# A change to a kernel

A Trainium2 kernel in raw Bass for eight cores. Each change is traced through the code before it is run; then its result is given, and at the end why.

## The inputs

From the reference program:

~~~python
D_MODEL = 1024
BATCH = 16
SEQ = 256
DEPTH = 2
DEC_BATCH = 2
DEC_SEQ = 2048
PAST_LEN = 512
GRID_W = 64
ROPE_THETA = 10000.0
NORM_EPS = 1e-6
Q_BLOCK = 128
WINDOW = 128
NEG_INF = -1e30
HEAD_DIM = 64
N_HEADS_A = 8
N_KV_A = 2
N_HEADS_B = 8
Q_LORA = 384
KV_LORA = 256
QK_NOPE = 64
QK_ROPE = 32
V_DIM_B = 64
N_HEADS_C = 16
N_KV_C = 2
D_FF = 2816
CONV_W = 3
N_EVEN = (DEPTH + 1) // 2
N_ODD = DEPTH // 2
IN_E = N_HEADS_A * HEAD_DIM + 2 * N_KV_A * HEAD_DIM + Q_LORA + KV_LORA + QK_ROPE
SPLIT_E = [N_HEADS_A * HEAD_DIM,
           N_HEADS_A * HEAD_DIM + N_KV_A * HEAD_DIM,
           N_HEADS_A * HEAD_DIM + 2 * N_KV_A * HEAD_DIM,
           N_HEADS_A * HEAD_DIM + 2 * N_KV_A * HEAD_DIM + Q_LORA,
           N_HEADS_A * HEAD_DIM + 2 * N_KV_A * HEAD_DIM + Q_LORA + KV_LORA]
MIX_E = N_HEADS_A * HEAD_DIM + N_HEADS_B * V_DIM_B
IN_O = N_HEADS_C * HEAD_DIM + 2 * N_KV_C * HEAD_DIM
MIX_O = N_HEADS_C * HEAD_DIM
def setup_inputs(seed: int = 0) -> dict:
    key = jax.random.key(seed)
    ks = jax.random.split(key, 32)
    def nrm(k, shape, scale=1.0):
        return jax.random.normal(k, shape, jnp.float32) * scale
    def gain(k, shape):
        return 1.0 + 0.1 * jax.random.normal(k, shape, jnp.float32)
    return {
        'x_prompt': nrm(ks[0], (BATCH, SEQ, D_MODEL)),
        'x_sample': nrm(ks[1], (DEC_BATCH, DEC_SEQ, D_MODEL)),
        'cache_a_k': nrm(ks[2], (DEC_BATCH, N_EVEN, PAST_LEN, N_KV_A, HEAD_DIM)),
        'cache_a_v': nrm(ks[3], (DEC_BATCH, N_EVEN, PAST_LEN, N_KV_A, HEAD_DIM)),
        'cache_b_ckv': nrm(ks[4], (DEC_BATCH, N_EVEN, PAST_LEN, KV_LORA)),
        'cache_b_kpe': nrm(ks[5], (DEC_BATCH, N_EVEN, PAST_LEN, QK_ROPE)),
        'cache_c_k': nrm(ks[6], (DEC_BATCH, N_ODD, PAST_LEN, N_KV_C, HEAD_DIM)),
        'cache_c_v': nrm(ks[7], (DEC_BATCH, N_ODD, PAST_LEN, N_KV_C, HEAD_DIM)),
        'c': nrm(ks[8], (DEC_BATCH, D_MODEL)),
        'c_ctx': nrm(ks[9], (D_MODEL,)),
        'w_mod': nrm(ks[10], (DEPTH, D_MODEL, 6 * D_MODEL), 0.5 * D_MODEL ** -0.5),
        'b_mod': nrm(ks[11], (DEPTH, 6 * D_MODEL), 0.01),
        'g_mix_norm': gain(ks[12], (DEPTH, D_MODEL)),
        'g_ffn_norm': gain(ks[13], (DEPTH, D_MODEL)),
        'w_in_e': nrm(ks[14], (N_EVEN, D_MODEL, IN_E), D_MODEL ** -0.5),
        'g_qnorm_a': gain(ks[15], (N_EVEN, HEAD_DIM)),
        'g_knorm_a': gain(ks[16], (N_EVEN, HEAD_DIM)),
        'g_cq_b': gain(ks[17], (N_EVEN, Q_LORA)),
        'w_uq_b': nrm(ks[18], (N_EVEN, Q_LORA, N_HEADS_B * (QK_NOPE + QK_ROPE)), Q_LORA ** -0.5),
        'g_ckv_b': gain(ks[19], (N_EVEN, KV_LORA)),
        'w_ukv_b': nrm(ks[20], (N_EVEN, KV_LORA, N_HEADS_B * (QK_NOPE + V_DIM_B)), KV_LORA ** -0.5),
        'w_out_e': nrm(ks[21], (N_EVEN, MIX_E, D_MODEL), MIX_E ** -0.5),
        'w_in_o': nrm(ks[22], (N_ODD, D_MODEL, IN_O), D_MODEL ** -0.5),
        'sink_c': nrm(ks[23], (N_ODD, N_HEADS_C)),
        'w_out_o': nrm(ks[24], (N_ODD, MIX_O, D_MODEL), MIX_O ** -0.5),
        'w_up': nrm(ks[25], (DEPTH, D_MODEL, 2 * D_FF), D_MODEL ** -0.5),
        'conv_w': nrm(ks[26], (DEPTH, CONV_W, D_FF), CONV_W ** -0.5),
        'conv_b': nrm(ks[27], (DEPTH, D_FF), 0.01),
        'w_down': nrm(ks[28], (DEPTH, D_FF, D_MODEL), D_FF ** -0.5),
        'g_final': gain(ks[29], (D_MODEL,)),
    }
~~~

## The kernel

This version passes the check below. Parts that the changes do not touch are left out, as marked.

~~~python
import itertools
import numpy as np
from contextlib import ExitStack
import concourse.bass as bass
import concourse.mybir as mybir
from concourse.bass_utils import run_bass_kernel_spmd
F32 = mybir.dt.float32
BF16 = mybir.dt.bfloat16
AF = mybir.ActivationFunctionType
ALU = mybir.AluOpType
AX = mybir.AxisListType
EPS = 1e-6
NCORES = 8
TP = 512
SEQ = 256
HALO = 130
TS = 512 + 2 * HALO
Q1OFF = 129
TQ1 = 514
# ... lines 20 to 24 left out
NCTX = 512
# ... lines 26 to 29 left out
NJ = 22
SC_A = 64 ** -0.5
SC_B = 96 ** -0.5
SC_C = 64 ** -0.5
def cdiv(a, b):
    return (a + b - 1) // b
def nchunks(T, maxn=512):
# ... lines 37 to 39 left out
def ttiles(T, tsz=128):
# ... lines 41 to 45 left out
        self.sem = sem
        self.n = 0
        self.b = 0
    def one(self):
        self.n += 1
        return 1
    def dma(self):
        self.n += 16
        return 16
class Hold:
    def __init__(self, b, before, full, at, empty, done):
        self.b, self.before, self.full, self.at, self.empty, self.done = b, before, full, at, empty, done
# ... lines 58 to 62 left out
    def alloc(self, name, dims, dt):
        nbytes = cdiv(int(np.prod(dims)) * (4 if dt == F32 else 2), 64) * 64
        for i, (a, b) in enumerate(self.free_list):
            if b - a >= nbytes:
                self.free_list[i:i + 1] = [(a + nbytes, b)] if b - a > nbytes else []
                self.live[name] = (a, a + nbytes)
                return self.nc.alloc_sbuf_tensor_at(name, [128] + list(dims), dt, offset=a)
        raise RuntimeError("no room for %s (%d): %s, live %s" % (name, nbytes, self.free_list, sorted((a, n) for n, (a, b) in self.live.items())))
    def free(self, *names):
        for name in names:
            self.free_list.append(self.live.pop(name))
        self.free_list.sort()
        out = []
        for a, b in self.free_list:
            if out and out[-1][1] == a:
                out[-1] = (out[-1][0], b)
            else:
                out.append((a, b))
        self.free_list = out
# ... lines 82 to 104 left out
    off = 0
# ... lines 106 to 125 left out
def build_program():
    nc = bass.Bass("TRN2", target_bir_lowering=False)
    T, V, A, G, Y = nc.tensor, nc.vector, nc.scalar, nc.gpsimd, nc.sync
# ... lines 129 to 155 left out
    d_wdn = din("w_down_r", [2, 8, 128, NJ, 128])
# ... lines 157 to 165 left out
    with st:
        sigs = {}
        def sig(name):
            sigs[name] = Sig(st.enter_context(nc.semaphore(name)))
            return sigs[name]
        mem = Mem(nc, cdiv(nc.sbuf_base, 64) * 64, 16512 + 212800)
        ps = st.enter_context(nc.psum_tensor("ps", [128, 8, 512], F32))
        banks = [ps[:, i, :] for i in range(8)]
        full = [sig("full%d" % i) for i in range(8)]
        empty = [sig("empty%d" % i) for i in range(8)]
# ... lines 176 to 180 left out
        def hold(b, wide=False, readers=1, by=None, at=0, told=True):
            own = [b, b + 1] if wide else [b]
            before = [last[x] for x in own if last[x]]
            nfull[b] += told
            if by is None:
                nempty[b] += readers
                by, at = empty[b], nempty[b]
            for x in own:
                last[x] = (by.sem, at)
            return Hold(b, before, full[b].sem, nfull[b], by.sem, at)
        def room(h):
            for s_, k in h.before:
                T.wait_ge(s_, k)
# ... lines 194 to 201 left out
        ld_mask, ld_band, ld_wino, ld_wouto, ld_ctx1, ld_tab1 = (sig("ld_mask"), sig("ld_band"), sig("ld_wino"),
                                                                  sig("ld_wouto"), sig("ld_ctx1"), sig("ld_tab1"))
        st_new = sig("st_new")
        ld_up = [sig("ld_up%d" % i) for i in range(4)]
        ld_dn = [sig("ld_dn%d" % i) for i in range(2)]
        ld_dx = [sig("ld_dx%d" % i) for i in range(8)]
# ... lines 208 to 211 left out
        n_sq, n_mm, n_rs, n_mul, n_out, n_msk = (sig("n_sq"), sig("n_mm"), sig("n_rs"), sig("n_mul"),
                                                 sig("n_out"), sig("n_msk"))
        r_sq, r_mm, r_rs = sig("r_sq"), sig("r_mm"), sig("r_rs")
        rp_g, rp_done = sig("rp_g"), sig("rp_done")
        p_kb, p_cb, p_kpe, p_vb = sig("p_kb"), sig("p_cb"), sig("p_kpe"), sig("p_vb")
        s_pe, s_qb, s_kpe, s_ones = sig("s_pe"), sig("s_qb"), sig("s_kpe"), sig("s_ones")
# ... lines 218 to 225 stand in the diff
        onesb = mem.alloc("onesb", [128], BF16)
        blkb = mem.alloc("blkb", [128], BF16)
        epsb = mem.alloc("epsb", [16], F32)
        siluc = mem.alloc("siluc", [8, 2], BF16)
        esink = mem.alloc("esink", [16], F32)
        mod = [mem.alloc("mod%d" % l, [48, 2], F32) for l in range(2)]
        gm = [[mem.alloc("gm%d_%d" % (l, k), [8, 2], F32) for k in range(2)] for l in range(2)]
        xTp = mem.alloc("xTp", [8, TP], F32)
        xTs = mem.alloc("xTs", [8, TS], F32)
        wm = [mem.alloc("wm%d" % i, [8, 256], BF16) for i in range(3)]
        def cst(name, a=None, b=None):
            lo, hi = CL[name]
            return consts[:, lo:hi] if a is None else consts[:, lo + a:lo + b]
        def mod_sh(l, k, c, j):
            return mod[l][:, (0 if k == 0 else 24) + c, j:j + 1]
        def mod_gate(l, k, c, j):
            return mod[l][:, (16 if k == 0 else 40) + c, j:j + 1]
        Y.dma_start(out=consts[:], in_=d_consts).then_inc(ld_const.sem, ld_const.dma())
        Y.dma_start(out=xTp[:], in_=d_xp).then_inc(ld_xp.sem, ld_xp.dma())
        Y.dma_start(out=swap[:], in_=d_swap).then_inc(ld_swap.sem, ld_swap.dma())
# ... lines 246 to 287 left out
        A.activation(esink[:], cst("sink"), AF.Exp).then_inc(own_act.sem, own_act.one())
# ... lines 289 to 293 left out
        rs = [mem.alloc("rs%d" % i, [512], F32) for i in range(3)]
        tm = [mem.alloc("tm%d" % i, [512], F32) for i in range(3)]
# ... lines 296 to 299 left out
        class Norm:
            def __init__(self, x, n, bank=None, own=None):
                self.x, self.n = x, n
                self.bank, self.h = bank, None
                self.i = plan["norm"]
                plan["norm"] += 1
                self.slot = None if own is not None else self.i % 3
                self.rs = rs[self.slot] if own is None else own
                self.g = {}
                if bank is None:
                    self.add_parts(range(8))
            def add_parts(self, cs):
                if self.h is None:
                    self.h = hold(ring() if self.bank is None else self.bank, told=False)
                for c in cs:
                    self.g[c] = plan["part"]
                    plan["part"] += 1
        def square_part(N, c):
            g = N.g[c]
            if g >= 4:
                A.wait_ge(n_mm.sem, g - 3)
            A.activation(sqr[g % 4][:, 0:N.n], N.x(c), AF.Square).then_inc(n_sq.sem, n_sq.one())
        def sum_part(N, c):
            g = N.g[c]
            if c == 0:
                room(N.h)
            T.wait_ge(n_sq.sem, g + 1)
            T.matmul(banks[N.h.b][:, 0:N.n], onesb[:], sqr[g % 4][:, 0:N.n], start=(c == 0), stop=(c == 7)
                     ).then_inc(n_mm.sem, n_mm.one())
        def norm_rstd(N):
            n = N.n
            A.wait_ge(n_mm.sem, N.g[7] + 1)
            if N.slot in rs_users:
                A.wait_ge(n_mul.sem, rs_users[N.slot].mul_done)
            A.activation(N.rs[:, 0:n], banks[N.h.b][:, 0:n], AF.Ln, bias=epsb[:, 0:1], scale=1.0 / 1024).then_inc(N.h.empty, 1)
            A.wait_ge(N.h.empty, N.h.done)
            A.activation(N.rs[:, 0:n], N.rs[:, 0:n], AF.Exp, scale=-0.5).then_inc(n_rs.sem, n_rs.one())
            N.ready = n_rs.n
            if N.slot is not None:
                rs_users[N.slot] = N
        def norm_sums(N):
            for c in range(8):
# ... lines 342 to 359 stand in the diff
                self.tiles, self.ones, self.inv = tiles, ones, inv
                self.i0, self.j = plan["sq"], plan["rs"]
                plan["sq"] += len(tiles)
                plan["rs"] += 1
# ... lines 364 to 388 left out
        rsp = mem.alloc("rsp", [TP], F32)
# ... lines 390 to 397 left out
        G.dma_start(out=wkv[:], in_=d_wkv).then_inc(ld_wkv.sem, ld_wkv.dma())
        for k in range(3, 8):
            mod_load(k)
        G.dma_start(out=wq[:], in_=d_wq).then_inc(ld_wq.sem, ld_wq.dma())
# ... lines 402 to 405 left out
        G.dma_start(out=wukv[:], in_=d_wukv).then_inc(ld_wukv.sem, ld_wukv.dma())
        G.dma_start(out=wuq[:], in_=d_wuq).then_inc(ld_wuq.sem, ld_wuq.dma())
        for k in range(8, 11):
            mod_load(k)
        G.dma_start(out=woute[:], in_=d_woute).then_inc(ld_woe.sem, ld_woe.dma())
# ... lines 411 to 433 left out
        hpe, hv = hold(ring()), hold(ring())
# ... lines 435 to 574 left out
        def p_sync():
            Y.wait_ge(hk.empty, hk.done)
            Y.dma_start(out=o_ak, in_=kf[:]).then_inc(st_new.sem, st_new.dma())
            Y.wait_ge(hv.empty, hv.done)
            Y.dma_start(out=o_av, in_=vf[:]).then_inc(st_new.sem, st_new.dma())
            Y.wait_ge(hpe.empty, hpe.done)
            Y.dma_start(out=o_kpe, in_=kpef[0:32, :]).then_inc(st_new.sem, st_new.dma())
            Y.wait_ge(hc1.empty, hc1.done)
            Y.dma_start(out=o_ckv, in_=cf[:]).then_inc(st_new.sem, st_new.dma())
        p_tensor()
        p_scalar()
# ... lines 586 to 601 stand in the diff
                        masked[len(tiles)] = nmask
                    tiles.append((u, ti, hold(2 * (slot % 2), wide=True)))
                    slot += 1
                    if u in mods and ti == un["modt"]:
# ... lines 606 to 616 left out
            def at_tensor():
                def pv(t):
                    u, ti, h = tiles[t]
                    un = units[u]
# ... lines 621 to 628 left out
                    for q, (tt, half, v_, c0, c1, first, last_) in need.get(ti, ()):
                        nk = un["tiles"][tt][0]
                        ins = T.matmul(banks[un["acc"][half].b][:, c0:c1], v_, pt[(un["t0"] + tt) % 6][:nk, half, c0:c1], start=first, stop=last_)
                        if lastuse[tt] == q:
                            ins.then_inc(hp_pv.sem, hp_pv.one())
                for t, (u, ti, h) in enumerate(tiles):
                    un = units[u]
                    if ti == 0:
                        for s_, k in un["ready"]:
                            T.wait_ge(s_, k)
                    nk, parts = un["tiles"][ti][:2]
                    room(h)
# ... lines 641 to 646 stand in the diff
                        for k, hm in un.get("modh", ()):
                            mod_pe(k, hm)
                for t in range(max(0, len(tiles) - lag), len(tiles)):
                    pv(t)
            def at_scalar():
                def fin(u):
# ... lines 653 to 655 left out
                    A.activation(rt[u % 2][:, 0:w], rt[u % 2][:, 0:w], AF.Ln).then_inc(own_act.sem, own_act.one())
                    A.wait_ge(own_act.sem, own_act.n)
                    A.activation(rt[u % 2][:, 0:w], rt[u % 2][:, 0:w], AF.Exp, scale=-1.0).then_inc(hp_rl.sem, hp_rl.one())
                pend = []
                for t, (u, ti, h) in enumerate(tiles):
                    un = units[u]
                    nk, parts, a, b, mask = un["tiles"][ti]
                    A.wait_ge(h.full, h.at)
                    if t >= 6:
                        A.wait_ge(hp_pv.sem, base_pv + t - 5)
                    A.activation(pt[t % 6][:nk, :, a:b], ps[:nk, h.b:h.b + 2, a:b], AF.Exp, scale=un["scale"]).then_inc(h.empty, 1)
                    if recip_act and pend and t >= pend[0][1]:
# ... lines 668 to 673 stand in the diff
            def at_vector():
# ... lines 675 to 693 stand in the diff
                    a0, a1 = un["acc"]
                    o_, r_ = ot[u % 2], rt[u % 2]
                    if un.get("sink") is None:
                        V.tensor_copy(r_[0:64, 0:w], banks[a0.b][64:128, 0:w]).then_inc(a0.empty, 1)
                    else:
                        s0, s1 = un["sink"]
                        V.tensor_scalar_add(r_[0:64, 0:w], banks[a0.b][64:128, 0:w], esink[64:128, s0:s0 + 1]).then_inc(a0.empty, 1)
                    V.tensor_copy(o_[0:64, 0:w], banks[a0.b][0:64, 0:w]).then_inc(a0.empty, 1)
                    V.tensor_copy(o_[64:128, 0:w], banks[a1.b][64:128, 0:w]).then_inc(a1.empty, 1)
                    if un.get("sink") is None:
                        V.tensor_copy(r_[64:128, 0:w], banks[a1.b][0:64, 0:w]).then_inc(a1.empty, 1)
                    else:
                        V.tensor_scalar_add(r_[64:128, 0:w], banks[a1.b][0:64, 0:w], esink[0:64, s1:s1 + 1]).then_inc(a1.empty, 1)
                    V.wait_ge(a0.empty, a0.done)
                    V.wait_ge(a1.empty, a1.done)
# ... lines 709 to 719 stand in the diff
            mem.free(*["pt%d" % i for i in range(6)], "ot0", "ot1", "rt0", "rt1")
        def full_pv(ntiles, vs, w):
            return [(t, half, vs(t, half), 0, w, t == 0, t == ntiles - 1) for t in range(ntiles) for half in range(2)]
        def prompt_units(npair, q, k, v, scale, out, ready, sink=lambda m: None):
            units = []
            for m in range(npair):
                tiles = [(128, [(half, k(m, half, s_ * SEQ + kt * 128, s_ * SEQ + kt * 128 + 128), q(m, half, s_ * SEQ, s_ * SEQ + SEQ),
                                 s_ * SEQ, s_ * SEQ + SEQ) for half in range(2) for s_ in range(2)], 0, TP, None) for kt in range(2)]
                pv = [(kt, half, v(m, 2 * s_ + kt, half), s_ * SEQ, s_ * SEQ + SEQ, kt == 0, kt == 1)
# ... lines 729 to 731 left out
        OTp = mem.alloc("OTp", [8, TP], BF16)
        units = prompt_units(4, lambda m, half, a, b: Qap[64 * half:64 * half + 64, m, a:b],
                             lambda m, half, a, b: Kap[64 * half:64 * half + 64, a:b],
                             lambda m, t, half: Vap[:, t, 64 * half:64 * half + 128], SC_A, lambda m: OTp[:, m, :],
                             lambda m: [(hq[m].empty, hq[m].done), (p_kb.sem, 1), (p_vb.sem, 2)])
# ... lines 737 to 750 left out
        def add_out(work, mm, l, k, lag=2, after=None):
# ... lines 752 to 768 left out
                    V.scalar_tensor_tensor(x, banks[h.b][:, 0:n], mod_gate(l, k, m, ch["cond"]), x, ALU.mult, ALU.add
                                           ).then_inc(h.empty, 1)
# ... lines 771 to 786 left out
        def project_out(wout, landed, ready, chunks, l):
            def mm(i, m, ch, h):
                if i == 0:
                    T.wait_ge(landed.sem, landed.n)
                    for s_, k in ready:
                        T.wait_ge(s_, k)
                for kc in range(8):
                    ins = T.matmul(banks[h.b][:, 0:ch["n"]], wout[:, kc, m * 128:(m + 1) * 128], ch["OT"](kc), start=(kc == 0), stop=(kc == 7))
                ins.then_inc(h.full, 1)
            work = [(m, ch, hold(ring(5))) for m in range(8) for ch in chunks]
            add_out(work, mm, l, 0)
            return work[-1][2]
# ... lines 799 to 1132 left out
        OTs = mem.alloc("OTs", [8, TS], BF16)
# ... lines 1134 to 1136 left out
        G.dma_start(out=woute[:], in_=d_woute).then_inc(ld_woe.sem, ld_woe.dma())
        nkt = NK0 // 128
        def latent_units(q, k, v, scale, out):
            units = []
            for m in range(4):
                for (a, b) in nchunks(TS):
                    tiles = [(128, [(half, k(m, half, t), q(m, half, a, b), 0, b - a) for half in range(2)], 0, b - a, None)
# ... lines 1144 to 1147 left out
        units = latent_units(lambda m, half, a, b: QaT[64 * half:64 * half + 64, m, a:b],
                             lambda m, half, t: KaT[64 * half:64 * half + 64, t * 128:(t + 1) * 128],
                             lambda m, t, half: Va[:, t, 64 * half:64 * half + 128], SC_A, lambda m, a, b: OTs[:, m, a:b])
# ... lines 1151 to 1153 left out
        units[0]["ready"] = [(rp_done.sem, rp_done.n), (s_ones.sem, s_ones.n)]
# ... lines 1155 to 1161 left out
        wup = [mem.alloc("wup%d" % i, [8, 256], BF16) for i in range(4)]
        wdn = [mem.alloc("wdn%d" % i, [NJ, 128], BF16) for i in range(2)]
        vmask = mem.alloc("vmask", [2, HALO], F32)
        rs_users.clear()
        wm[:] = [mem.alloc("wmx%d" % i, [8, 256], BF16) for i in range(3)]
# ... lines 1167 to 1173 stand in the diff
            G.dma_start(out=wdn[q % 2][:], in_=d_wdn[l, m]).then_inc(ld_dn[q % 2].sem, ld_dn[q % 2].dma())
        for e in (G, Y):
            e.wait_ge(hp_fin.sem, hp_fin.n)
        Y.dma_start(out=vmask[:], in_=d_vmask).then_inc(ld_mask.sem, ld_mask.dma())
# ... lines 1178 to 1194 left out
        for ch in cs:
            ch["OT"] = lambda kc, a=ch["a"], b=ch["b"]: OTs[:, kc, a:b]
        out_s = project_out(woute, ld_woe, [(hp_fin.sem, hp_fin.n)], cs, 0)
        mem.free("woute2", "OTs")
# ... lines 1199 to 1205 stand in the diff
            seq += [(jj, u) for jj in range(first, NJ) for u in range(len(units))]
            base = ff_act.n
            pos = {ju: i for i, ju in enumerate(seq)}
            work, modh = [], {}
# ... lines 1210 to 1214 left out
            def taps(U):
                (g0, g1), (v0, v1) = U["g"], U["v"]
                return v0 - g0, (1 if v0 == g0 else 0), (v1 - v0 if v1 < g1 else v1 - v0 - 1)
            def up_pool():
                todo = [(lastof[jj - 4], 0, jj) for jj in range(4, NJ)] + [(i, 1, k + 3) for i, k in mods_at.items() if k + 3 < 48]
# ... lines 1220 to 1234 stand in the diff
                        for kc in range(8):
                            if u not in seen:
                                T.wait_ge(*U["ready"](kc))
                            ins = T.matmul(banks[h.b][:, 0:c1 - c0], wup[q % 4][:, kc, w0:w0 + 128], U["h"][:, kc, c0:c1],
                                           start=(kc == 0), stop=(kc == 7))
                        ins.then_inc(h.full, 1)
# ... lines 1241 to 1243 left out
            def up_scalar():
                for i in range(len(seq) + 1):
                    if i < len(seq):
                        jj, u = seq[i]
                        (v0, v1), (hg, hv), s_ = units[u]["v"], work[i], taps(units[u])[0]
                        A.wait_ge(hg.full, hg.at)
                        if i >= 4:
                            A.wait_ge(ff_act.sem, base + i - 3)
                        A.activation(ct[i % 4][:, 0:v1 - v0], banks[hg.b][:, s_:s_ + v1 - v0], AF.Identity, bias=cb[:, jj:jj + 1],
                                     scale=cw[:, jj, 1:2]).then_inc(ff_c1.sem, ff_c1.one())
                    if i >= 1:
                        v0, v1 = units[seq[i - 1][1]]["v"]
                        A.wait_ge(ff_c2.sem, base + i)
                        A.activation(ct[(i - 1) % 4][:, 0:v1 - v0], ct[(i - 1) % 4][:, 0:v1 - v0], AF.Silu
                                     ).then_inc(ff_silu.sem, ff_silu.one())
            def up_vector():
                for i in range(len(seq) + 1):
                    if i < len(seq):
                        jj, u = seq[i]
# ... lines 1263 to 1280 left out
                    if i >= 1:
                        jj, u = seq[i - 1]
                        U, hv = units[u], work[i - 1][1]
                        n = U["v"][1] - U["v"][0]
                        V.wait_ge(hv.full, hv.at)
                        V.wait_ge(ff_silu.sem, base + i)
                        V.tensor_tensor(actT[:, jj, U["off"]:U["off"] + n], ct[(i - 1) % 4][:, 0:n], banks[hv.b][:, 0:n], ALU.mult
                                        ).then_inc(ff_act.sem, ff_act.one())
# ... lines 1289 to 1295 left out
        def ffn_down(l, acted, chunks, lag=1, resident=None, after=None):
# ... lines 1297 to 1300 left out
            def dn_mm(i, m, ch, h):
                q = l * 8 + m
                if resident is None:
                    w = wdn[q % 2]
                    T.wait_ge(ld_dn[q % 2].sem, 16 * (q // 2 + 1))
                else:
                    w = resident[m]
# ... lines 1308 to 1315 stand in the diff
                nc_ = len(chunks)
                for m in range(2, 8):
                    h = dwork[(m - 1) * nc_ - 1][2]
                    G.wait_ge(h.full, h.at)
# ... lines 1320 to 1327 left out
        actT = mem.alloc("actT", [NJ, Tact], BF16)
        ct = [mem.alloc("ct%d" % i, [512], F32) for i in range(4)]
        for ch in cs:
            norm_apply(ch["norm"], 0, 1, 1, h2s[:, :, ch["a"]:ch["b"]])
        V.wait_ge(ld_mask.sem, 16)
        for ch, (c0, c1), strip in ((cs[0], (0, HALO), 0), (cs[1], (TS - HALO, TS), 1)):
            V.wait_ge(n_out.sem, ch["norm"].out0 + 8)
            V.tensor_tensor(h2s[:, :, c0:c1], h2s[:, :, c0:c1], vmask[:, strip, :].unsqueeze(1).broadcast_to([128, 8, HALO]), ALU.mult
                            ).then_inc(n_msk.sem, n_msk.one())
        units = [dict(h=h2p, ready=lambda kc: (n_out.sem, NF.out0 + kc + 1), g=(0, TP), v=(0, TP), segs=2, off=0),
                 dict(h=h2s, ready=lambda kc: (n_msk.sem, 1), g=(0, 387), v=(0, 386), segs=1, off=TP),
# ... lines 1339 to 1349 stand in the diff
        G.dma_start(out=wino[:], in_=d_wino).then_inc(ld_wino.sem, ld_wino.dma())
        V.wait_ge(mod_add.sem, 48)
        ff0 = ffn_down(0, acted, chunks)
        mem.free("actT")
# ... lines 1354 to 1357 left out
        QcP = mem.alloc("QcP", [8, TP], BF16)
        KcP = mem.alloc("KcP", [TP], BF16)
        VcP = mem.alloc("VcP", [4, 192], BF16)
        kf = mem.alloc("kf1", [TP], F32)
        vf = mem.alloc("vf1", [4, 128], F32)
        QcS = mem.alloc("QcS", [8, TQ1], BF16)
        KcS = mem.alloc("KcS", [NK1T * K1T], BF16)
        VcS = mem.alloc("VcS", [NK1T, 192], BF16)
        KcX = mem.alloc("KcX", [NCTX], BF16)
        VcX = mem.alloc("VcX", [4, 192], BF16)
# ... lines 1368 to 1371 left out
        wouto = mem.alloc("wouto", [8, 1024], BF16)
# ... lines 1373 to 1377 left out
        G.dma_start(out=KcX[:], in_=d_cck).then_inc(ld_ctx1.sem, ld_ctx1.dma())
        for b in range(2):
            G.dma_start(out=VcX[:, :, 128 * b:128 * b + 64], in_=d_ccv[:, :, 64 * b:64 * b + 64]).then_inc(ld_ctx1.sem, ld_ctx1.dma())
        G.dma_start(out=wouto[:], in_=d_wouto).then_inc(ld_wouto.sem, ld_wouto.dma())
        norm_apply(NP1, 1, 0, 0, h1p)
        for ch in c1:
            norm_apply(ch["norm"], 1, 0, 1, h1s[:, :, ch["a"]:ch["b"]])
        pk, pv = hold(ring()), hold(ring())
# ... lines 1386 to 1437 left out
        tiles = [(1024, K1OFF + a, b - a, KcS[:, a:b]) for a, b in kcs]
# ... lines 1439 to 1452 left out
                    T.wait_ge(n_out.sem, c1[min(i, 1)]["norm"].out0 + kc + 1)
# ... lines 1454 to 1472 left out
        def s1_scalar():
            for i, (c0, o, n, out) in enumerate(tiles):
# ... lines 1475 to 1477 left out
                if i == 1:
                    for j in range(NK1T):
                        h = sv[j // 4]
                        A.wait_ge(h.full, h.at)
                        ins = A.activation(VcS[0:K1T, j, :].rearrange("p (b d) -> p b d", d=64)[:, 0:3:2, :],
                                           banks[h.b][0:K1T, (j % 4) * 128:(j % 4) * 128 + 128].rearrange("p (b d) -> p b d", b=2),
                                           AF.Copy, scale=cst("validk1", j, j + 1)[0:K1T])
                        if j in (3, NK1T - 1):
                            ins.then_inc(h.empty, 1)
        def s1_vector():
            V.wait_ge(ld_tab1.sem, 16)
            for i, (c0, o, n, out) in enumerate(tiles):
# ... lines 1490 to 1492 left out
                V.tensor_tensor(w2[:, 0:n], banks[t.hp.b][:, 0:n], tab1[:, 1, o:o + n], ALU.mult).then_inc(t.hp.empty, 1)
                V.tensor_tensor(w1[:, 0:n], qgf[t.r % 2][:, 0:n], tab1[:, 0, o:o + n], ALU.mult).then_inc(own_dve.sem, own_dve.one())
                V.wait_ge(own_dve.sem, own_dve.n)
                V.tensor_tensor(out, w1[:, 0:n], w2[:, 0:n], ALU.add).then_inc(rp_done.sem, rp_done.one())
                tt_last[q] = t2_last[0] = (rp_done.sem, rp_done.n)
# ... lines 1498 to 1500 left out
        mem.free("wino", "h1p", "h1s", "tab1", "qg10", "qg11", "u10", "u11", "u2")
        OTp = mem.alloc("OTp1", [8, TP], BF16)
        OTs = mem.alloc("OTs1", [8, TQ1], BF16)
        units = prompt_units(8, lambda m, half, a, b: QcP[64 * half:64 * half + 64, m, a:b],
# ... lines 1505 to 1510 stand in the diff
                             for half in range(2)], 0, b - a, None) for t in range(4)]
                vs = [(VcX, t, 128) for t in range(4)]
                for j in range(NK1T):
                    lo, hi = max(a, K1T * j - 256), min(b, K1T * j + K1T)
                    if lo < hi:
                        tl.append((K1T, [(half, KcS[64 * half:64 * half + 64, j * K1T:(j + 1) * K1T], QcS[64 * half:64 * half + 64, m, lo:hi],
                                          lo - a, hi - a) for half in range(2)], lo - a, hi - a, band[0:K1T, j, lo:hi]))
# ... lines 1518 to 1539 stand in the diff
            edge = vmask[:, 0, HALO - 1:HALO] if q == 0 else vmask[:, 1, 0:1]
# ... lines 1541 to 1554 stand in the diff
            for c in range(8):
                V.scalar_tensor_tensor(N.x(c), N.x(c), cst("gfin", c, c + 1), N.rs[:, 0:512], ALU.mult, ALU.mult
                                       ).then_inc(y_done.sem, y_done.one())
# ... lines 1558 to 1566 stand in the diff
        Y.wait_ge(st_new.sem, st_new.n)
    return nc
def _prep_shared(inp):
    f = lambda k: np.asarray(inp[k], np.float32)
# ... lines 1571 to 1592 left out
    kc = wino[:, 1024:1152].reshape(1024, 2, 64)[:, :, EO64].reshape(1024, 128)
    sh["w_in_o"] = rows(np.concatenate([qc, kc, wino[:, 1152:1280]], axis=1))
    sh["w_out_o"] = rows(f("w_out_o")[0].reshape(16, 64, 1024)[HEADS_C].reshape(1024, 1024))
    wup = f("w_up")
# ... lines 1597 to 1606 left out
    band = ((np.abs(d) <= 128) & (p < K1T)).astype(np.float32)
# ... lines 1608 to 1640 left out
    cond = np.stack([_fm(f("c_ctx"), 8), _fm(f("c")[sb], 8)], axis=-1)
# ... lines 1642 to 1691 left out
~~~

## The check

Each version is built for the chip and then run in the instruction-level simulator with its race detector on. The run must end, and the outputs must be finite and agree with the reference within bounds. A version can fail by a data race, a semaphore race, a deadlock, NaN or inf, wrong values, a read of memory that it has not written, or a refusal by the build. The simulator fills memory that was never written with NaN and refuses most reads of bytes that still belong to an earlier tile. The race detector takes semaphore waits and drains, with what follows from them, as order. Queue order serves between TensorE's matmuls and transposes, except in the row-tile case below; on another engine it does not order a compute instruction's write after an earlier compute instruction's read, whatever the distance. It also counts as data races, when nothing orders them, two engines on one PSUM bank and 32-partition quadrant, reads included; two matmuls from different row tiles of one tiling mode into one bank and quadrant; and two Pool instructions in which different Q7 cores both read or both write the same 16 partitions, the cores being counted from each operand's start partition. A wait on an engine's compute instruction covers its earlier compute instructions. Most reads of SBUF or PSUM bytes last written under another tensor's name are refused, padding included.

## Change 1, to the kernel above

~~~diff
--- before.py
+++ after.py
@@ -218,8 +218,8 @@
         hp_pv, hp_rl, hp_fin = sig("hp_pv"), sig("hp_rl"), sig("hp_fin")
         hp_msk, ld_kpe = sig("hp_msk"), sig("ld_kpe")
         c_q, c_k, c_v, c_t = sig("c_q"), sig("c_k"), sig("c_v"), sig("c_t")
-        up_done, dn_done, ff_c1, ff_c2, ff_c3, ff_silu, ff_act = (sig("up_done"), sig("dn_done"), sig("ff_c1"), sig("ff_c2"),
-                                                                  sig("ff_c3"), sig("ff_silu"), sig("ff_act"))
+        up_done, dn_done, ff_c1, ff_c2, ff_c3, ff_silu, ff_s, ff_act = (sig("up_done"), sig("dn_done"), sig("ff_c1"), sig("ff_c2"),
+                                                                  sig("ff_c3"), sig("ff_silu"), sig("ff_s"), sig("ff_act"))
         y_done = sig("y_done")
         consts = mem.alloc("consts", [NCONST], F32)
         swap = mem.alloc("swap", [128], F32)
@@ -342,18 +342,22 @@
                 square_part(N, c)
                 sum_part(N, c)
             norm_rstd(N)
+        def norm_part_dve(N, c):
+            g = N.out0 + c
+            if g >= 3:
+                V.wait_ge(n_out.sem, g - 2)
+            V.tensor_tensor(tm[g % 3][:, 0:N.n], N.x(c), N.rs[:, 0:N.n], ALU.mult).then_inc(n_mul.sem, n_mul.one())
+        def norm_part_act(N, c, l, k, j, dst):
+            g = N.out0 + c
+            A.wait_ge(n_mul.sem, g + 1)
+            A.activation(dst[:, c, :], tm[g % 3][:, 0:N.n], AF.Identity, bias=mod_sh(l, k, c, j),
+                         scale=gm[l][k][:, c, j:j + 1]).then_inc(n_out.sem, n_out.one())
         def norm_apply(N, l, k, j, dst):
-            n = N.n
             V.wait_ge(n_rs.sem, N.ready)
             N.out0 = n_out.n
             for c in range(8):
-                g = N.out0 + c
-                if g >= 3:
-                    V.wait_ge(n_out.sem, g - 2)
-                V.tensor_tensor(tm[g % 3][:, 0:n], N.x(c), N.rs[:, 0:n], ALU.mult).then_inc(n_mul.sem, n_mul.one())
-                A.wait_ge(n_mul.sem, g + 1)
-                A.activation(dst[:, c, :], tm[g % 3][:, 0:n], AF.Identity, bias=mod_sh(l, k, c, j),
-                             scale=gm[l][k][:, c, j:j + 1]).then_inc(n_out.sem, n_out.one())
+                norm_part_dve(N, c)
+                norm_part_act(N, c, l, k, j, dst)
             N.mul_done = n_mul.n
         class Group:
             def __init__(self, tiles, ones, inv):
@@ -586,16 +590,16 @@
         p_vector()
         p_sync()
         mem.free("hTp", "cqp", "ckvp", "kpep")
-        def pair_attention(units, recip_act, mods=(), lag=2):
+        def pair_attention(units, recip_act, mods=(), lag=2, fill=None):
             pt = [mem.alloc("pt%d" % i, [2, units[0]["w"]], BF16) for i in range(6)]
-            ot = [mem.alloc("ot%d" % i, [512], F32) for i in range(2)]
-            rt = [mem.alloc("rt%d" % i, [512], F32) for i in range(2)]
+            ot = [mem.alloc("ot%d" % i, [units[0]["w"]], F32) for i in range(2)]
+            rt = [mem.alloc("rt%d" % i, [units[0]["w"]], F32) for i in range(2)]
             base_pv, base_fin, base_rl = hp_pv.n, hp_fin.n, hp_rl.n
             tiles, slot, masked, nmask = [], 0, {}, hp_msk.n
             for u, un in enumerate(units):
                 un["t0"] = len(tiles)
                 un["modt"] = min(4, len(un["tiles"]) - 1)
-                un["acc"] = [hold(4 + 2 * (u % 2) + half, readers=2, told=False) for half in range(2)]
+                un["acc"] = [hold((4 if un.get("one") else 4 + 2 * (u % 2)) + half, readers=2, told=False) for half in range(2)]
                 for ti in range(len(un["tiles"])):
                     if un["tiles"][ti][4] is not None:
                         nmask += 1
@@ -641,6 +645,8 @@
                     for (half, k_, q_, c0, c1) in parts:
                         ins = T.matmul(banks[h.b + half][:nk, c0:c1], k_, q_, start=True, stop=True)
                     ins.then_inc(h.full, 1)
+                    if fill is not None:
+                        fill[0](t)
                     if t >= lag:
                         pv(t - lag)
                     if ti == un["modt"]:
@@ -668,6 +674,8 @@
                         fin(pend.pop(0)[0])
                     if ti == len(un["tiles"]) - 1:
                         pend.append((u, t + lag + 2))
+                    if fill is not None:
+                        fill[1](t)
                 for u, t in pend:
                     if recip_act:
                         fin(u)
@@ -675,19 +683,29 @@
                 def scale_out(u):
                     un = units[u]
                     w = un["w"]
-                    V.wait_ge(hp_rl.sem, base_rl + u + 1)
-                    V.tensor_tensor(un["out"], ot[u % 2][:, 0:w], rt[u % 2][:, 0:w], ALU.mult).then_inc(hp_fin.sem, hp_fin.one())
+                    e = G if un.get("pool") else V
+                    e.wait_ge(hp_rl.sem, base_rl + u + 1)
+                    e.tensor_tensor(un["out"], ot[u % 2][:, 0:w], rt[u % 2][:, 0:w], ALU.mult).then_inc(hp_fin.sem, hp_fin.one())
+                def recip(u):
+                    r_ = rt[u % 2]
+                    w = units[u]["w"]
+                    V.reciprocal(r_[:, 0:w], r_[:, 0:w]).then_inc(hp_rl.sem, hp_rl.one())
+                    scale_out(u)
                 for u, un in enumerate(units):
                     w = un["w"]
                     for k, hm in un.get("modh", ()):
                         mod_dve(k, hm)
                     for ti, (nk, parts, a, b, mask) in enumerate(un["tiles"]):
+                        t = un["t0"] + ti
+                        if fill is not None and u >= 1 and ti == 3:
+                            recip(u - 1)
                         if mask is not None:
-                            t = un["t0"] + ti
                             h = tiles[t][2]
                             V.wait_ge(h.empty, h.done)
                             V.tensor_tensor(pt[t % 6][:nk, :, a:b], pt[t % 6][:nk, :, a:b],
                                             mask.unsqueeze(1).broadcast_to([nk, 2, b - a]), ALU.mult).then_inc(hp_msk.sem, hp_msk.one())
+                        if fill is not None:
+                            fill[2](t)
                     V.wait_ge(hp_pv.sem, base_pv + un["t0"] + len(un["tiles"]))
                     if u >= 2:
                         V.wait_ge(hp_fin.sem, base_fin + u - 1)
@@ -709,11 +727,12 @@
                     if recip_act:
                         if u >= 1:
                             scale_out(u - 1)
-                    else:
-                        V.reciprocal(r_[:, 0:w], r_[:, 0:w]).then_inc(hp_rl.sem, hp_rl.one())
-                        scale_out(u)
+                    elif fill is None:
+                        recip(u)
                 if recip_act:
                     scale_out(len(units) - 1)
+                elif fill is not None:
+                    recip(len(units) - 1)
             at_tensor()
             at_scalar()
             at_vector()
@@ -1167,7 +1186,7 @@
         h2p = mem.alloc("h2p", [8, TP], BF16)
         h2s = mem.alloc("h2s", [8, TS], BF16)
         def up_load(q):
-            l, jj = q // NJ, q % NJ
+            l, jj = min(q // NJ, 1), q % NJ
             G.dma_start(out=wup[q % 4][:], in_=d_wup[l, jj]).then_inc(ld_up[q % 4].sem, ld_up[q % 4].dma())
         def dn_load(q):
             l, m = q // 8, q % 8
@@ -1199,7 +1218,7 @@
         band = mem.alloc("band", [NK1T, TQ1], BF16)
         G.wait_ge(out_s.full, out_s.at)
         G.dma_start(out=band[:], in_=d_band).then_inc(ld_band.sem, ld_band.dma())
-        def ffn_up(l, units, first, mods_at={}, resident=None):
+        def ffn_up(l, units, first, actT, q0, mods_at={}, resident=()):
             cw = cst("convw%d" % l).rearrange("p (j k) -> p j k", k=3)
             cb = cst("convb%d" % l)
             seq = [(jj, u) for u in range(len(units)) for jj in range(first)]
@@ -1220,15 +1239,16 @@
                 for i, what, k in sorted(todo):
                     if what == 0:
                         G.wait_ge(work[i][1].full, work[i][1].at)
-                        up_load(l * NJ + k)
-                        if resident is not None and 6 <= k < 14:
-                            G.dma_start(out=resident[k - 6][:], in_=d_wdn[l, k - 6]).then_inc(ld_dx[k - 6].sem, ld_dx[k - 6].dma())
+                        up_load(q0 + k)
+                        for m, at in resident:
+                            if at == k:
+                                dx_load(m)
                     else:
                         mod_load(k)
             def up_tensor():
                 seen = set()
                 for i, (jj, u) in enumerate(seq):
-                    U, (hg, hv), q = units[u], work[i], l * NJ + jj
+                    U, (hg, hv), q = units[u], work[i], q0 + jj
                     T.wait_ge(ld_up[q % 4].sem, 16 * (q // 4 + 1))
                     for h, (c0, c1), w0 in ((hg, U["g"], 0), (hv, U["v"], 128)):
                         room(h)
@@ -1308,8 +1328,8 @@
                     T.wait_ge(ld_dx[m].sem, 16)
                 for jj in range(NJ):
                     if m == 0 and (jj == 0 or jj >= NJ - 3):
-                        T.wait_ge(ff_act.sem, max(acted(max(jj, NJ - 4), u) for u in ch["units"]))
-                    ins = T.matmul(banks[h.b][:, 0:ch["n"]], w[:, jj, :], actT[:, jj, ch["off"]:ch["off"] + ch["n"]],
+                        T.wait_ge(ff_act.sem, max([acted(max(jj, NJ - 4), u) for u in ch["units"]] or [p_acted]))
+                    ins = T.matmul(banks[h.b][:, 0:ch["n"]], w[:, jj, :], ch["act"][:, jj, ch["off"]:ch["off"] + ch["n"]],
                                    start=(jj == 0), stop=(jj == NJ - 1))
                 ins.then_inc(h.full, 1)
             def dn_pool():
@@ -1339,11 +1359,11 @@
                  dict(h=h2s, ready=lambda kc: (n_msk.sem, 2), g=(385, TS), v=(386, TS), segs=1, off=TP + 386)]
         NP1 = Norm(lambda c: xTp[:, c, :], TP, bank=5)
         c1 = window(0, nchunks(TS), 0, 1)
-        chunks = [dict(x=NP1.x, n=TP, cond=0, norm=NP1, off=0, units=[0])]
+        chunks = [dict(x=NP1.x, n=TP, cond=0, norm=NP1, act=actT, off=0, units=[0])]
         for q, ch in enumerate(c1):
-            ch.update(off=TP + ch["a"], units=[1 + q] if q == 0 else [1, 2])
+            ch.update(act=actT, off=TP + ch["a"], units=[1 + q] if q == 0 else [1, 2])
             chunks.append(ch)
-        acted, up0 = ffn_up(0, units, 4, {12 + 2 * q: 24 + q for q in range(24)})
+        acted, up0 = ffn_up(0, units, 4, actT, 0, {12 + 2 * q: 24 + q for q in range(24)})
         mem.free("h2p", "h2s", "wmx0", "wmx1", "wmx2")
         wino = mem.alloc("wino", [8, 1280], BF16)
         G.wait_ge(up0.full, up0.at)
@@ -1505,6 +1525,9 @@
                              lambda m, half, a, b: KcP[64 * half:64 * half + 64, a:b],
                              lambda m, t, half: VcP[:, t, 64 * half:64 * half + 128], SC_C, lambda m: OTp[:, m, :],
                              lambda m: [(pq[m].empty, pq[m].done), (c_k.sem, 1), (c_v.sem, 1)], lambda m: (m, m + 8))
+        pair_attention(units, True)
+        mem.free("QcP", "KcP", "VcP")
+        units = []
         for m in range(8):
             for a, b in qcs:
                 tl = [(128, [(half, KcX[64 * half:64 * half + 64, t * 128:(t + 1) * 128], QcS[64 * half:64 * half + 64, m, a:b], 0, b - a)
@@ -1518,22 +1541,153 @@
                         vs.append((VcS, j, K1T))
                 pvs = [(i, half, v_[0:nk, t, 64 * half:64 * half + 128], tl[i][2], tl[i][3], i == 0, i == len(tl) - 1)
                        for i, (v_, t, nk) in enumerate(vs) for half in range(2)]
-                units.append(dict(scale=SC_C, w=b - a, tiles=tl, pv=pvs, out=OTs[:, m, a:b], sink=(m, m + 8),
+                units.append(dict(scale=SC_C, w=b - a, tiles=tl, pv=pvs, out=OTs[:, m, a:b], sink=(m, m + 8), one=True, pool=True,
                                   ready=[(rp_done.sem, rp_done.n), (sv[1].empty, sv[1].done), (c_t.sem, 1), (ld_ctx1.sem, ld_ctx1.n)]))
         V.wait_ge(ld_band.sem, 16)
         V.wait_ge(rp_done.sem, rp_done.n)
-        pair_attention(units, True)
-        mem.free("QcP", "KcP", "VcP", "QcS", "KcS", "VcS", "KcX", "VcX", "band")
+        mem.free("wdn0", "wdn1", "rsp")
+        th = [mem.alloc("th%d" % i, [512], F32) for i in range(2)]
         h2p = mem.alloc("h2p1", [8, TP], BF16)
+        actP = mem.alloc("actP", [NJ, TP], BF16)
+        resident = [mem.alloc("wdx%d" % m, [NJ, 128], BF16) for m in range(2)]
+        cw1, cb1 = cst("convw1").rearrange("p (j k) -> p j k", k=3), cst("convb1")
+        p_fin = hp_fin.n
+        hop = [hold(6) for m in range(8)]
+        NP2 = Norm(lambda c: xTp[:, c, :], TP, bank=7)
+        NP2.add_parts(range(8))
+        p_base = ff_act.n
+        hgv = [(hold(6, by=ff_c2, at=p_base + j + 1), hold(7, by=ff_act, at=p_base + j + 1)) for j in range(NJ)]
+        p_acted = p_base + NJ
+        OP0, FF0 = 7, 45
+        def dx_load(m):
+            G.dma_start(out=resident[m][:], in_=d_wdn[1, m]).then_inc(ld_dx[m].sem, ld_dx[m].dma())
+        def op_pe(m, part):
+            h = hop[m]
+            if part == 0:
+                room(h)
+                if m == 0:
+                    T.wait_ge(ld_wouto.sem, ld_wouto.n)
+                    T.wait_ge(hp_fin.sem, p_fin)
+            for kc in range(4 * part, 4 * part + 4):
+                ins = T.matmul(banks[h.b], wouto[:, kc, m * 128:(m + 1) * 128], OTp[:, kc, :], start=(kc == 0), stop=(kc == 7))
+            if part == 1:
+                ins.then_inc(h.full, 1)
+        def op_dve(m):
+            h = hop[m]
+            V.wait_ge(h.full, h.at)
+            V.scalar_tensor_tensor(xTp[:, m, :], banks[h.b], mod_gate(1, 0, m, 0), xTp[:, m, :], ALU.mult, ALU.add).then_inc(h.empty, 1)
+        def op_act(m):
+            A.wait_ge(hop[m].empty, hop[m].done)
+            square_part(NP2, m)
+        def up_pe(j, what, part):
+            q, h = NJ + j, hgv[j][what]
+            if part == 0:
+                T.wait_ge(ld_up[q % 4].sem, 16 * (q // 4 + 1))
+                room(h)
+            for kc in range(4 * part, 4 * part + 4):
+                if j == 0 and what == 0:
+                    T.wait_ge(n_out.sem, NP2.out0 + kc + 1)
+                ins = T.matmul(banks[h.b], wup[q % 4][:, kc, 128 * what:128 * what + 128], h2p[:, kc, :], start=(kc == 0), stop=(kc == 7))
+            if part == 1:
+                ins.then_inc(h.full, 1)
+        def up_c1(j):
+            hg = hgv[j][0]
+            A.wait_ge(hg.full, hg.at)
+            if j >= 4:
+                A.wait_ge(ff_act.sem, p_base + j - 3)
+            A.activation(ct[j % 4][:], banks[hg.b], AF.Identity, bias=cb1[:, j:j + 1], scale=cw1[:, j, 1:2]).then_inc(ff_c1.sem, ff_c1.one())
+        def up_left(j):
+            c_ = ct[j % 4][:].rearrange("p (s t) -> p s t", s=2)
+            g_ = banks[hgv[j][0].b].rearrange("p (s t) -> p s t", s=2)
+            V.wait_ge(ff_c1.sem, p_base + j + 1)
+            V.scalar_tensor_tensor(c_[:, :, 1:SEQ], g_[:, :, 0:SEQ - 1], cw1[:, j, 0:1], c_[:, :, 1:SEQ], ALU.mult, ALU.add
+                                   ).then_inc(ff_c3.sem, ff_c3.one())
+        def up_right(j):
+            c_ = ct[j % 4][:].rearrange("p (s t) -> p s t", s=2)
+            g_ = banks[hgv[j][0].b].rearrange("p (s t) -> p s t", s=2)
+            V.wait_ge(ff_c3.sem, j + 1)
+            V.scalar_tensor_tensor(c_[:, :, 0:SEQ - 1], g_[:, :, 1:SEQ], cw1[:, j, 2:3], c_[:, :, 0:SEQ - 1], ALU.mult, ALU.add
+                                   ).then_inc(ff_c2.sem, ff_c2.one())
+        def up_tanh(j):
+            A.wait_ge(ff_c2.sem, p_base + j + 1)
+            if j >= 2:
+                A.wait_ge(ff_act.sem, p_base + j - 1)
+            A.activation(th[j % 2][:], ct[j % 4][:], AF.Tanh, scale=0.5).then_inc(ff_silu.sem, ff_silu.one())
+            G.wait_ge(ff_silu.sem, p_base + j + 1)
+            G.scalar_tensor_tensor(th[j % 2][:], th[j % 2][:], 1.0, ct[j % 4][:], ALU.add, ALU.mult).then_inc(ff_s.sem, ff_s.one())
+        def up_mult(j):
+            hv = hgv[j][1]
+            V.wait_ge(hv.full, hv.at)
+            V.wait_ge(ff_s.sem, j + 1)
+            V.scalar_tensor_tensor(actP[:, j, :], banks[hv.b], 0.5, th[j % 2][:], ALU.mult, ALU.mult).then_inc(ff_act.sem, ff_act.one())
+        def up_next(j):
+            G.wait_ge(hgv[j][1].full, hgv[j][1].at)
+            up_load(NJ + j + 4)
+        def fill_pe(t):
+            m, r = divmod(t - OP0, 3)
+            if 0 <= m < 8 and r < 2:
+                op_pe(m, r)
+            if 1 <= m <= 8 and r == 2:
+                sum_part(NP2, m - 1)
+            j, ti = 2 * ((t - FF0) // 9), (t - FF0) % 9
+            if j >= 0:
+                for jj, what, part in {0: [(j, 0, 0)], 1: [(j, 0, 1)], 2: [(j, 1, 0), (j, 1, 1)], 4: [(j + 1, 0, 0)], 5: [(j + 1, 0, 1)],
+                                       6: [(j + 1, 1, 0)], 7: [(j + 1, 1, 1)]}.get(ti, ()):
+                    up_pe(jj, what, part)
+        def fill_act(t):
+            m, r = divmod(t - OP0 - 1, 3)
+            if 0 <= m < 8 and r == 2:
+                op_act(m)
+            if t == OP0 + 27:
+                norm_rstd(NP2)
+            if OP0 + 29 <= t < OP0 + 37:
+                norm_part_act(NP2, t - OP0 - 29, 1, 1, 0, h2p)
+            j, ti = 2 * ((t - FF0) // 9), (t - FF0) % 9
+            if j >= 0:
+                if ti == 1:
+                    up_c1(j)
+                if ti == 3:
+                    up_tanh(j)
+                if ti == 4:
+                    up_next(j)
+                if ti == 5:
+                    up_c1(j + 1)
+                if ti == 7:
+                    up_tanh(j + 1)
+                if ti == 8:
+                    up_next(j + 1)
+        def fill_dve(t):
+            m, r = divmod(t - OP0, 3)
+            if 0 <= m < 8 and r == 1:
+                op_dve(m)
+            if OP0 + 28 <= t < OP0 + 36:
+                if t == OP0 + 28:
+                    V.wait_ge(n_rs.sem, NP2.ready)
+                norm_part_dve(NP2, t - OP0 - 28)
+            j, ti = 2 * ((t - FF0) // 9), (t - FF0) % 9
+            if j >= 0:
+                if ti == 1:
+                    up_left(j)
+                if ti == 2:
+                    up_right(j)
+                if ti in (5, 6):
+                    (up_left if ti == 5 else up_right)(j + 1)
+                if ti == 5:
+                    up_mult(j)
+                if ti == 8:
+                    up_mult(j + 1)
+        NP2.out0 = n_out.n
+        for m in range(2):
+            dx_load(m)
+        pair_attention(units, False, fill=(fill_pe, fill_act, fill_dve))
+        NP2.mul_done = n_mul.n
+        mem.free("QcS", "KcS", "VcS", "KcX", "VcX", "band", "th0", "th1", "OTp1")
         h2s = mem.alloc("h2s1", [8, TQ1], BF16)
-        NP2 = Norm(lambda c: xTp[:, c, :], TP, bank=5)
         c2 = window(Q1OFF, qcs, 1, 0)
         for ch in c2:
             ch["OT"] = lambda kc, a=ch["a"], b=ch["b"]: OTs[:, kc, a:b]
-        chunks = [dict(x=NP2.x, n=TP, cond=0, norm=NP2, OT=lambda kc: OTp[:, kc, :])] + c2
-        out1 = project_out(wouto, ld_wouto, [(hp_fin.sem, hp_fin.n)], chunks, 1)
-        mem.free("wouto", "OTp1", "OTs1")
-        norm_apply(NP2, 1, 1, 0, h2p)
+        out1 = project_out(wouto, ld_wouto, [(hp_fin.sem, hp_fin.n)], c2, 1)
+        mem.free("wouto", "OTs1", "h2p1")
         for ch in c2:
             norm_apply(ch["norm"], 1, 1, 1, h2s[:, :, ch["a"]:ch["b"]])
         for q, (ch, col) in enumerate(((c2[0], 0), (c2[1], TQ1 - 1))):
@@ -1541,14 +1695,13 @@
             V.wait_ge(n_out.sem, ch["norm"].out0 + 8)
             V.tensor_tensor(h2s[:, :, col:col + 1], h2s[:, :, col:col + 1], edge.unsqueeze(1).broadcast_to([128, 8, 1]), ALU.mult
                             ).then_inc(n_msk.sem, n_msk.one())
-        actT = mem.alloc("actT1", [NJ, TP + 512], BF16)
+        actS = mem.alloc("actS", [NJ, 512], BF16)
         NP3 = Norm(lambda c: xTp[:, c, :], TP, bank=5)
         NS3 = Norm(lambda c: xTs[:, c, OWNOFF:OWNOFF + 512], 512, bank=6)
-        units = [dict(h=h2p, ready=lambda kc: (n_out.sem, NP2.out0 + kc + 1), g=(0, TP), v=(0, TP), segs=2, off=0),
-                 dict(h=h2s, ready=lambda kc: (n_msk.sem, 4), g=(0, 258), v=(1, 257), segs=1, off=TP),
-                 dict(h=h2s, ready=lambda kc: (n_msk.sem, 4), g=(256, TQ1), v=(257, 513), segs=1, off=TP + 256)]
-        chunks = [dict(x=NP3.x, n=TP, cond=0, norm=NP3, off=0, units=[0]),
-                  dict(x=NS3.x, n=512, cond=1, norm=NS3, off=TP, units=[1, 2])]
+        units = [dict(h=h2s, ready=lambda kc: (n_msk.sem, 4), g=(0, 258), v=(1, 257), segs=1, off=0),
+                 dict(h=h2s, ready=lambda kc: (n_msk.sem, 4), g=(256, TQ1), v=(257, 513), segs=1, off=256)]
+        chunks = [dict(x=NP3.x, n=TP, cond=0, norm=NP3, act=actP, off=0, units=[]),
+                  dict(x=NS3.x, n=512, cond=1, norm=NS3, act=actS, off=0, units=[0, 1])]
         A.wait_ge(out1.full, out1.at)
         def final(N, out):
             V.wait_ge(n_rs.sem, N.ready)
@@ -1558,9 +1711,9 @@
                 if c % 4 == 3:
                     Y.wait_ge(y_done.sem, y_done.n)
                     Y.dma_start(out=out[0][:, c - 3:c + 1, :], in_=out[1][:, c - 3:c + 1, out[2]:out[2] + 512]).then_inc(st_y.sem, st_y.dma())
-        mem.free("wdn0", "wdn1", "rsp")
-        resident = [mem.alloc("wdx%d" % m, [NJ, 128], BF16) for m in range(8)]
-        acted, up1 = ffn_up(1, units, 4, resident=resident)
+        resident[2:] = [mem.alloc("wdx%d" % m, [NJ, 128], BF16) for m in range(2, 8)]
+        acted, up1 = ffn_up(1, units, 4, actS, 2 * NJ, resident=[(m, 9 + 2 * m) for m in range(2, 7)])
+        dx_load(7)
         ffn_down(1, acted, chunks, resident=resident, after=(9, lambda: final(NP3, (o_yp, xTp, 0))))
         final(NS3, (o_ys, xTs, OWNOFF))
         Y.wait_ge(st_y.sem, st_y.n)
~~~

### Trace

1. The diff, hunk by hunk.
- A semaphore `ff_s` is added.
- `norm_apply` is split into `norm_part_dve` and `norm_part_act`, with the same waits.
- `pair_attention` gains `fill`. `ot` and `rt` shrink to the unit width, `one` units accumulate in banks 4 and 5 only, and `pool` units run `scale_out` on the Pool queue. With `fill`, the reciprocal is delayed to tile 3 of the next unit.
- `up_load` clamps the layer. `ffn_up` takes `actT`, `q0` and a list `resident`. `dn_mm` takes `ch["act"]` and `p_acted`.
- Layer 1 attention is split in two. The prompt units run first, then the sample units run with prompt out-projection, norm and FFN-up as fill on banks 6 and 7, with new tiles `th`, `actP`, `wdx0` and `wdx1`.
- The tail works on the sample only, with `actS`.

2. `norm_apply` split. `norm_part_dve` computes `g = N.out0 + c` and waits for `n_out` at `g - 2`. The removed body did the same, and `N.out0` is still set before the loop. In the fill, `NP2.out0 = n_out.n` is set before `pair_attention`, and no other norm_apply runs in between. This closes.

3. Weight slots. Does `up_load` skip or repeat a slot? `up_next(0)` loads q = 26 into slot 2, where q = 22 stood, after `hgv[0][1].full`, which follows both matmul groups of j = 0. `up_next(21)` loads q = 47, which is l = min(2, 1) = 1 and jj = 3. `ffn_up` with `q0 = 44` then starts its own loads at q = 48, jj = 4. Each slot's loads stay consecutive, so `16 * (q // 4 + 1)` still names the right load. The preloads of q = 22 to 25 stand in lines left out.

4. Unit and tile counts. The fill places two j per 9 tiles from `FF0 = 45`: 11 groups end at t = 143, so it presumes 16 units of 9 tiles. `K1T` and `NK1T` are defined in lines left out. A K1T of 110 with 7 tiles gives five band tiles for both [0, 257) and [257, 514), plus four context tiles, which makes 9. The count is consistent with that.

5. Banks. Score holds take `hold(2 * (slot % 2), wide=True)`, so banks 0 to 3. Accumulators take 4 and 5, out-projection and gate take 6, NP2 and value take 7. `hgv` gate holds release by `ff_c2`, which V raises after `up_right`; V reaches that after `ff_c1`, so the ACT read of bank 6 is covered too. No two engines are left on one bank unordered here.

6. Operand legality of the new Pool work. `G.scalar_tensor_tensor` reads `th` and `ct`, and `scale_out` reads `ot` and `rt`, all in SBUF. The Trainium skill's PSUM page says GpSimd cannot touch PSUM, and none of these operands is there.

7. Delayed reciprocal. `rt[(u-1) % 2]` is reciprocated at tile 3 of unit u, after V waited for `a0.empty` and `a1.empty` at the end of unit u-1. Unit u writes the other slot. The order holds.

8. Pool queue order. In which order do the G instructions land in the Pool stream? The closing lines are `at_tensor()`, `at_scalar()`, `at_vector()`, run one after the other in Python. `fill[1](t)` stands in `at_scalar`; it calls `up_tanh`, which emits `G.wait_ge(ff_silu.sem, p_base + j + 1)` and the G operation, and `up_next`, which emits another G wait and a load. All 22 of these are emitted while `at_scalar` runs. `scale_out` is called by `recip` in `at_vector`, later. So every `e.tensor_tensor(un["out"], ...)` with `e = G` sits behind all 22 fill steps in the Pool stream. The Trainium skill's architecture page gives each engine its own instruction stream with one program counter, so a G wait blocks what follows it.

9. Who needs the first `scale_out`? V, at the end of unit 2, runs `if u >= 2: V.wait_ge(hp_fin.sem, base_fin + u - 1)`, that is base_fin + 1. Only `scale_out` raises `hp_fin`, and here it runs on G. Base counts agree: `p_fin` and `base_fin` are both `hp_fin.n` after the prompt units. With 9 tiles per unit, V stops after `fill[2](26)`.

10. Can G reach that `scale_out` anyway? Its first fill instruction waits for `ff_silu` at p_base + 1, raised by ACT's `up_tanh(0)` at t = 48. ACT there first waits for `ff_c2` at p_base + 1, which V raises in `up_right(0)`, at t = 47 in V's stream. V is stopped at t = 26. A second path agrees: `up_pe(0, 0, 0)` waits for `n_out`, which needs `n_mul` from `norm_part_dve` at V's t = 35 to 42. Neither can run before V passes unit 2.

11. Is the cycle complete? V waits for `hp_fin`, raised by G; G waits for `ff_silu`, raised by ACT; ACT waits for `ff_c2`, raised by V beyond its stop. No other instruction raises `ff_silu` to p_base + 1: `up_scalar` of layer 0 ended at p_base, and the later `ffn_up` is traced after the attention. Exact tile counts do not matter, provided unit 2 ends before t = 47, as it does for any unit of up to 15 tiles.

12. Remaining places. `dx_load(0)` and `dx_load(1)` are issued on G with no printed wait after `mem.free("QcP", "KcP", "VcP")` and `mem.free("wdn0", "wdn1", "rsp")`. If a `wdx` tile lands on bytes that the prompt attention still reads, its DMA would race with them. The addresses and G's earlier waits stand in lines left out, so this stays a possibility. In the tail, `acted` for the empty unit list falls to `p_acted`, and `actP` is complete by then.

13. Weighing. The wait cycle of steps 8 to 11 is met on every schedule, in unit 2 of the sample attention. The unwaited `wdx` loads are a weaker, address-dependent risk of a race that would come earlier. The forecast is a hang: the Pool stream holds the output scaling behind fill work that cannot start until that scaling is done.

Verdict before the run: it deadlocks (chance of passing: 3 in 100).

### Result

The version was refused by the build.

~~~text
ValueError: I-14229: Engine Pool is invalid for TensorScalarPtr instruction. Must be DVE. A scalar_tensor_tensor runs only on the Vector engine (DVE), and the compiler refuses the program. Use nc.vector.scalar_tensor_tensor
  line 737, in pair_attention: at_scalar()
  line 678, in at_scalar: fill[1](t)
  line 1650, in fill_act: up_tanh(j)
  line 1617, in up_tanh: G.scalar_tensor_tensor(th[j % 2][:], th[j % 2][:], 1.0, ct[j % 4][:], ALU.add, ALU.mult).then_inc(ff_s.sem, ff_s.one())
~~~

## Trying a fix

The build refuses `G.scalar_tensor_tensor` in `up_tanh` (line 1617): a TensorScalarPtr must run on DVE. Step 6 checked only its operands' memory. A repair that stays on Pool can form `(th + 1) * ct` from legal Pool instructions: `th * ct`, a wait, then adding `ct`, using the `tensor_tensor` form that `scale_out` uses. This refusal hid the deadlock of steps 8 to 11; emitting both Pool parts from `fill_dve` interleaves them with `scale_out`. Two more places are changed. `up_right` waits for `ff_c3` at `j + 1` without a base, which would be too low only if left-out lines raise `ff_c3`; `ff_c3.n` names `up_left(j)`. No printed wait orders the `wdx` loads of step 12, or the first sample `pt` writes, after the prompt's last scaling; both queues now wait for `p_fin`.

~~~diff
--- before.py
+++ after.py
@@ -1606,5 +1606,5 @@
             c_ = ct[j % 4][:].rearrange("p (s t) -> p s t", s=2)
             g_ = banks[hgv[j][0].b].rearrange("p (s t) -> p s t", s=2)
-            V.wait_ge(ff_c3.sem, j + 1)
+            V.wait_ge(ff_c3.sem, ff_c3.n)
             V.scalar_tensor_tensor(c_[:, :, 0:SEQ - 1], g_[:, :, 1:SEQ], cw1[:, j, 2:3], c_[:, :, 0:SEQ - 1], ALU.mult, ALU.add
                                    ).then_inc(ff_c2.sem, ff_c2.one())
@@ -1614,10 +1614,13 @@
                 A.wait_ge(ff_act.sem, p_base + j - 1)
             A.activation(th[j % 2][:], ct[j % 4][:], AF.Tanh, scale=0.5).then_inc(ff_silu.sem, ff_silu.one())
+        def up_pair(j):
             G.wait_ge(ff_silu.sem, p_base + j + 1)
-            G.scalar_tensor_tensor(th[j % 2][:], th[j % 2][:], 1.0, ct[j % 4][:], ALU.add, ALU.mult).then_inc(ff_s.sem, ff_s.one())
+            G.tensor_tensor(th[j % 2][:], th[j % 2][:], ct[j % 4][:], ALU.mult).then_inc(ff_s.sem, ff_s.one())
+            G.wait_ge(ff_s.sem, 2 * j + 1)
+            G.tensor_tensor(th[j % 2][:], th[j % 2][:], ct[j % 4][:], ALU.add).then_inc(ff_s.sem, ff_s.one())
         def up_mult(j):
             hv = hgv[j][1]
             V.wait_ge(hv.full, hv.at)
-            V.wait_ge(ff_s.sem, j + 1)
+            V.wait_ge(ff_s.sem, 2 * j + 2)
             V.scalar_tensor_tensor(actP[:, j, :], banks[hv.b], 0.5, th[j % 2][:], ALU.mult, ALU.mult).then_inc(ff_act.sem, ff_act.one())
         def up_next(j):
@@ -1649,12 +1652,8 @@
                 if ti == 3:
                     up_tanh(j)
-                if ti == 4:
-                    up_next(j)
                 if ti == 5:
                     up_c1(j + 1)
                 if ti == 7:
                     up_tanh(j + 1)
-                if ti == 8:
-                    up_next(j + 1)
         def fill_dve(t):
             m, r = divmod(t - OP0, 3)
@@ -1671,4 +1670,10 @@
                 if ti == 2:
                     up_right(j)
+                if ti == 3:
+                    up_pair(j)
+                if ti == 4:
+                    up_next(j)
+                if ti == 7:
+                    up_pair(j + 1)
                 if ti in (5, 6):
                     (up_left if ti == 5 else up_right)(j + 1)
@@ -1676,6 +1681,9 @@
                     up_mult(j)
                 if ti == 8:
+                    up_next(j + 1)
                     up_mult(j + 1)
         NP2.out0 = n_out.n
+        for e in (G, A):
+            e.wait_ge(hp_fin.sem, p_fin)
         for m in range(2):
             dx_load(m)
~~~

Pool now runs only `tensor_tensor`, and each `scale_out(u - 1)` enters its queue before the fill work of the same unit, so V's wait for `hp_fin` no longer depends on later V work. `ff_s` counts two per j, matched by `2 * j + 2`. The `p_fin` waits rest on prompt work that uses no Pool compute. Remaining risks are left-out lines: tile addresses, the space for `wdx2` to `wdx7`, and ordering in the tail. Passing is more likely than not. Chance of passing: 70 in 100.

The patched version passed the check.

The run confirms that the two-instruction Pool form builds and that the whole version passes; the patched version was not run on a chip. It cures the refusal. "Pool now runs only `tensor_tensor`" is true of compute alone: DMA starts remain on `G`. The `ff_c3.n` hunk guessed at left-out lines. No run tested it or the `p_fin` waits alone, and those may order more than needed.

## Why change 1 failed

The rule is the message's own: a scalar_tensor_tensor builds only on the Vector engine, wherever its operands lie. Before the change, each one in the printed lines was issued on `V`, so none could meet it. The split keeps the value up to rounding, since (th + 1) * ct equals th * ct + ct. No run shows the wait cycle or a race in this version; those hunks answer separate matters.

On a chip. The build refuses this version, so no program exists and nothing reaches a chip.

The trace in hindsight. Step 6 is true of memory but stops short. It asked only where the operands lie and let the instruction pass because none is in PSUM. It never asked whether Pool accepts that opcode. In the printed code every other scalar_tensor_tensor is issued on `V`, which was reason to check opcode against engine.

The cycle of steps 8 to 11 recounts correctly. It is not run, because the build refuses first, so step 13's forecast of a hang named the wrong failure. The patched version does not have it, as `up_pair` and `up_next` are called from `fill_dve`.

Step 12's `dx_load` calls there stand behind a `G` wait for `p_fin`; whether the addresses needed it is not shown.

Step 1's last line is too wide. The tail's out-projection, the norms before the FFN and `ffn_up` are on the sample only, but `ffn_down` still takes the prompt chunk with `act=actP`, and `final(NP3, (o_yp, xTp, 0))` still follows. The result does not turn on this.

To carry over. When a change moves an instruction to another engine, or adds one there, check that the engine accepts that opcode before checking its operands' memory: scalar_tensor_tensor builds only on the Vector engine. A build refusal is met before any wait cycle found in the same version.
